# A change to a kernel

A Trainium2 kernel in Tile for eight cores. Each change is traced through the code before it is run; then its result is given, and at the end why.

## The inputs

From the reference program:

~~~python
D_MODEL = 1024
BATCH = 1
SEQ = 256
DEPTH = 1
CHUNK = 64
RNN_WIDTH = 1024
RNN_BLOCKS = 16
RNN_BLOCK_DIM = RNN_WIDTH // RNN_BLOCKS
CONV_WIDTH = 4
LRU_C = 8.0
FOX_HEADS = 16
FOX_HEAD_DIM = 64
FOX_WIDTH = FOX_HEADS * FOX_HEAD_DIM
QUERY_BLOCK = 128
N_BRANCHES = 2
IN_COLS = 2 * RNN_WIDTH + 3 * FOX_WIDTH + FOX_HEADS + N_BRANCHES * D_MODEL
N_EXPERTS = 32
TOP_K = 4
D_FF = 1024
SWIGLU_LIMIT = 7.0
SWIGLU_ALPHA = 1.702
RMS_EPS = 1e-6
kernel_name = "hybrid_rglru_fox_moe_block"
_drawn_inputs = setup_float32
def setup_float32(seed: int = 0) -> dict:
    key = jax.random.key(0)
    ks = jax.random.split(key, 24)
    f32 = jnp.float32
    nrm = lambda k, shape, scale: jax.random.normal(k, shape, f32) * scale
    u = jax.random.uniform(ks[9], (RNN_WIDTH,), f32, 0.9, 0.999)
    sig_l = u ** (1.0 / LRU_C)
    lru_lambda = jnp.log(sig_l) - jnp.log1p(-sig_l)
    return {
        "x": nrm(ks[0], (BATCH, SEQ, D_MODEL), 1.0),
        "g_mix": 1.0 + nrm(ks[1], (D_MODEL,), 0.02),
        "w_in": nrm(ks[2], (D_MODEL, IN_COLS), D_MODEL ** -0.5),
        "conv_w": nrm(ks[3], (CONV_WIDTH, RNN_WIDTH), CONV_WIDTH ** -0.5),
        "conv_b": nrm(ks[4], (RNN_WIDTH,), 0.01),
        "w_rg": nrm(ks[5], (RNN_BLOCKS, RNN_BLOCK_DIM, RNN_BLOCK_DIM), RNN_BLOCK_DIM ** -0.5),
        "b_rg": nrm(ks[6], (RNN_WIDTH,), 0.01),
        "w_ig": nrm(ks[7], (RNN_BLOCKS, RNN_BLOCK_DIM, RNN_BLOCK_DIM), RNN_BLOCK_DIM ** -0.5),
        "b_ig": nrm(ks[8], (RNN_WIDTH,), 0.01),
        "lru_lambda": lru_lambda,
        "b_f": 2.0 + nrm(ks[10], (FOX_HEADS,), 0.1),
        "w_lru_out": nrm(ks[11], (RNN_WIDTH, D_MODEL), RNN_WIDTH ** -0.5),
        "w_fox_out": nrm(ks[12], (FOX_WIDTH, D_MODEL), FOX_WIDTH ** -0.5),
        "w_o": nrm(ks[13], (D_MODEL, D_MODEL), D_MODEL ** -0.5),
        "g_ffn": 1.0 + nrm(ks[14], (D_MODEL,), 0.02),
        "w_router": nrm(ks[15], (D_MODEL, N_EXPERTS), D_MODEL ** -0.5),
        "b_router": nrm(ks[16], (N_EXPERTS,), 0.01),
        "w_gate_up": nrm(ks[17], (N_EXPERTS, D_MODEL, 2 * D_FF), D_MODEL ** -0.5),
        "b_gate_up": nrm(ks[18], (N_EXPERTS, 2 * D_FF), 0.01),
        "w_down": nrm(ks[19], (N_EXPERTS, D_FF, D_MODEL), D_FF ** -0.5),
        "b_down": nrm(ks[20], (N_EXPERTS, D_MODEL), 0.01),
        "g_final": 1.0 + nrm(ks[21], (D_MODEL,), 0.02),
    }
def setup_float32(seed=0):
    import zlib
    import numpy as np
    out = dict(_drawn_inputs(seed))
    spreads = {}
    factors = {'b_rg': 26.616, 'b_ig': 25.74, 'b_gate_up': 8.0, 'b_down': 8.0, 'g_final': 20.972}
    for name, (base, spread) in spreads.items():
        noise = np.random.default_rng([zlib.crc32(name.encode()), seed]).standard_normal(out[name].shape)
        drawn = base * np.exp(spread * noise) if base else spread * noise
        out[name] = __import__('jax').numpy.asarray(drawn.astype(out[name].dtype))
    for name, factor in factors.items():
        out[name] = (out[name] * factor).astype(out[name].dtype)
    return out
def setup_inputs():
    return {k: jnp.asarray(v).astype(jnp.bfloat16) for k, v in setup_float32(0).items()}
~~~

## The kernel

This version passes the check below. Lines that stand in the diff are not repeated here, as marked.

~~~python
import numpy as np
import ml_dtypes
import concourse.bass as bass
import concourse.tile as tile
from concourse import mybir
_N_CORES = 8
_ALL = ("core_a", "core_b", "hbm")
# ... lines 8 to 17 stand in the diff
        "conv_w": (None, _ALL),
        "conv_b": (_ALL,),
        "w_rg": (_ALL, None, None),
        "b_rg": (_ALL,),
        "w_ig": (_ALL, None, None),
        "b_ig": (_ALL,),
        "lru_lambda": (_ALL,),
        "b_f": (_ALL,),
        "w_lru_out": (None, _ALL),
        "w_fox_out": (None, _ALL),
        "w_o": (_ALL, None),
        "w_gate_up": (_ALL, None, None),
        "b_gate_up": (_ALL, None),
        "w_down": (_ALL, None, None),
# ... lines 32 to 52 stand in the diff
    groups = [list(range(_N_CORES))]
# ... lines 54 to 71 stand in the diff
            sems=7,
        ) as cc:
# ... lines 74 to 211 stand in the diff
    V.tensor_scalar(sp4, sp, 4.0, None, ALU.mult)
# ... lines 213 to 240 stand in the diff
    pk = proj("k")
    V.tensor_copy(kT[:], pk[:])
    plx = proj("lx")
    xpad = sb.tile([128, 260], F32, name="xpad")
    V.memset(xpad[:, 0:4], 0.0)
    S.copy(xpad[:, 4:260], plx[:])
    xc = sb.tile([128, 256], F32, name="xc")
# ... lines 248 to 255 stand in the diff
    thr = sb.tile([128, 256], F32, name="thr", tag="s1")
    thi = sb.tile([128, 256], F32, name="thi", tag="s2")
    S.activation(thr[:], pg[:, 0, :], ACT.Tanh, bias=hbr, scale=0.5)
    S.activation(thi[:], pg[:, 1, :], ACT.Tanh, bias=hbi, scale=0.5)
    av = sb.tile([128, 256], F32, name="av", tag="s3")
    tl = sb.tile([128, 256], F32, name="tl", tag="s4")
    S.activation(av[:], thr[:], ACT.Exp, bias=nsp4, scale=nsp4)
    S.activation(tl[:], thr[:], ACT.Tanh, bias=sp4, scale=sp4)
# ... lines 264 to 269 stand in the diff
    S.copy(zg[:], plg[:])
    S.activation(z2[:], plg[:], ACT.Square)
    V.tensor_scalar(z2[:], z2[:], 0.044715, 1.0, ALU.mult, ALU.add)
# ... lines 273 to 346 stand in the diff
            T.matmul(pAB[:, i, :], w[:, k, :], y[:, k, :], start=(k == 0), stop=(k == 7))
# ... lines 348 to 356 stand in the diff
            T.matmul(pp2[:], mg[:, h * 128:h * 128 + 128], wo[:, n * 512:n * 512 + 512], start=True, stop=True)
            if n:
                S.mul(part[:, h, n * 512:n * 512 + 512], pp2[:], 0.5)
# ... lines 360 to 365 stand in the diff
            for h in range(2):
                T.matmul(b[32 * q:32 * q + 32, :], sel[h], r[:, h, q * 256:q * 256 + 256],
                         start=(h == 0), stop=(h == 1), tile_position=(0, 32 * q))
# ... lines 369 to 392 stand in the diff
            T.matmul(plo[:], xt[:, f, q * 32:q * 32 + 32], wrg[:, q * 2 + f, :],
                     start=(q == 0 and f == 0), stop=(q == 3 and f == 1))
    lg = sb.tile([32, 32], F32, name="lg")
    V.scalar_tensor_tensor(lg[:], plo[:], rs2[0:32, :], brb[:], ALU.mult, ALU.add)
    t8 = sb.tile([32, 8], F32, name="t8")
    V.max(t8[:], lg[:])
    r8 = sb.tile([32, 8], F32, name="r8")
    V.memset(r8[:], -3.0e38)
    V.tensor_copy(r8[:, 0:4], t8[:, 0:4])
    lr = sb.tile([32, 32], F32, name="lr")
    V.match_replace(lr[:], r8[:], lg[:], -3.0e38)
    mk = sb.tile([32, 32], F32, name="mk")
    V.tensor_tensor(mk[:], lr[:], lg[:], ALU.not_equal)
    nm = sb.tile([32, 3], F32, name="nm")
    V.tensor_scalar(nm[:, 0:1], t8[:, 0:1], -1.0, None, ALU.mult)
    e4 = sb.tile([32, 4], F32, name="e4")
    S.activation(e4[:], t8[:, 0:4], ACT.Exp, bias=nm[:, 0:1], accum_out=nm[:, 1:2])
    ew = sb.tile([32, 32], F32, name="ew")
    S.activation(ew[:], lg[:], ACT.Exp, bias=nm[:, 0:1])
    V.reciprocal(nm[:, 2:3], nm[:, 1:2])
    wt = sb.tile([32, 32], F32, name="wt")
    V.scalar_tensor_tensor(wt[:], ew[:], nm[:, 2:3], mk[:], ALU.mult, ALU.mult)
    bcast(Wl[:], wt[:], 4, rearrange="R (h j) (S e) -> S (R j) (h e)", sizes={"h": 2, "e": 4, "S": 8})
# ... lines 416 to 422 stand in the diff
    P = sb.tile([128, 2, 4, CAP], BF, name="P", tag="s4")
# ... lines 424 to 430 stand in the diff
            for h in range(2):
                T.matmul(b[:, f, :], tall[:, d2 * 2 + h, f * 128:f * 128 + 128], P[:, h, :, :],
                         start=(h == 0), stop=(h == 1))
        if d2 % 2:
            S.copy(tg[:, d2 * 2:d2 * 2 + 2, :], b[:])
        else:
            V.tensor_copy(tg[:, d2 * 2:d2 * 2 + 2, :], b[:])
    Pw = sb.tile([128, 2, 4, CAP], BF, name="Pw", tag="s5")
    for h in range(2):
        V.tensor_tensor(Pw[:, h, :, :], P[:, h, :, :],
                        Wl[:, 4 * h:4 * h + 4].unsqueeze(2).broadcast_to([128, 4, CAP]), ALU.mult)
# ... lines 442 to 498 stand in the diff
            b = bank([128, 512], F32, "cmb")
            T.matmul(b[:], WT[:, h, :], bdn[:, ns], start=True, stop=False)
            for pi in range(2):
                T.matmul(b[:], Gm[:, pi, h, :], ys[pi][:, ns], start=False, stop=(pi == 1))
            if n:
# ... lines 504 to 518 stand in the diff
~~~

## The check

Each version is built for the chip and then run in the instruction-level simulator with its race detector on. The run must end, and the outputs must be finite and agree with the reference within bounds. A version can fail by a data race, a semaphore race, a deadlock, NaN or inf, wrong values, a read of memory that it has not written, or a refusal by the build. The simulator fills memory that was never written with NaN and refuses most reads of bytes that still belong to an earlier tile. Tile gives a tile its slot at its first write; tiles of one tag take their slots in the order in which the code first writes them, while other ready work may be reordered; a deadlock over slots is found when the kernel is built.

## Change 1, to the kernel above

~~~diff
--- before.py
+++ after.py
@@ -8,10 +8,12 @@
 ACT = mybir.ActivationFunctionType
 ALU = mybir.AluOpType
 BF = mybir.dt.bfloat16
+FH = mybir.dt.float16
 F32 = mybir.dt.float32
+I32 = mybir.dt.int32
 AX = mybir.AxisListType
 CAP = 64
-NCH = 25
+NCH = 28
 EPS = 1e-6
 def input_shard_spec() -> dict[str, tuple]:
     return {
@@ -32,21 +34,13 @@
         "b_down": (_ALL, None),
     }
 def _constants():
-    c = np.zeros((128, 1152), np.float32)
-    p = np.arange(128)
-    c[:, 0:128] = np.eye(128)
-    c[:, 128:256] = np.where(p[None, :] <= p[:, None], 0.0, -1e30)
-    c[:, 256:384] = p[:, None] < p[None, :]
+    c = np.zeros((9, 128, 64), np.float32)
     for h in range(2):
         for j in range(16):
             for r in range(8):
-                c[r * 16 + j, 384 + 32 * h + h * 16 + j] = 1.0
-    c[:, 448:576] = (p[:, None] % 32) == (p[None, :] % 32)
-    c[:, 576:640] = np.arange(64)[None, :]
-    c[:, 640:768] = 1.0
-    c[0:4, 768:896] = (p[None, :] // 32) == np.arange(4)[:, None]
-    c[0:4, 896:1152] = (np.arange(256)[None, :] // 64) == np.arange(4)[:, None]
-    return c.astype(ml_dtypes.bfloat16)
+                c[0, r * 16 + j, 32 * h + h * 16 + j] = 1.0
+                c[1 + r, r * 16 + j, 32 * h + h * 16 + j] = 1.0
+    return c.reshape(9 * 128, 64).astype(ml_dtypes.bfloat16)
 def kernel(tc: tile.TileContext, ins: dict, outs: list) -> None:
     nc = tc.nc
     out = outs[0]
@@ -54,18 +48,17 @@
     cdram = nc.inline_tensor(_constants(), name="consts")
     with (
         tc.sbuf_pool(name="sb", bufs=1) as sb,
-        tc.sbuf_pool(name="wch", bufs=NCH) as wgu_pool,
+        tc.sbuf_pool(name="wch", bufs=NCH) as wpool,
         tc.sbuf_pool(name="work", bufs=2) as wk,
         tc.psum_pool(name="ps", bufs=8) as ps,
     ):
         def bank(shape, dt=F32, name="b"):
             return ps.tile(shape, dt, name=name, tag="bank")
-        Ylru = sb.tile([128, 8, 256], BF, name="Ylru")
-        Yfox = sb.tile([128, 8, 256], BF, name="Yfox")
-        rx2 = sb.tile([128, 2, 1024], BF, name="rx2")
-        tall = sb.tile([128, 8, 256], BF, name="tall")
+        Ylru = sb.tile([128, 8, 256], FH, name="Ylru")
+        Yfox = sb.tile([128, 8, 256], FH, name="Yfox")
+        rx2 = sb.tile([128, 2, 1024], FH, name="rx2")
+        tall = sb.tile([128, 8, 256], FH, name="tall")
         Wl = sb.tile([128, 8], F32, name="Wl")
-        rfin, fin = rx2, Ylru
         with tc.collective(
             replica_groups=groups,
             shared_outs=[t[:] for t in (Ylru, Yfox, rx2, tall, Wl)],
@@ -74,138 +67,183 @@
             def bcast(dst, src, k, **pat):
                 inc = cc.remote_dma_broadcast_einops(dst, src, remote_sem=cc.sems[k], **pat)
                 cc.wait_inc(cc.sems[k], inc, acquire=[dst])
-            _body(tc, nc, ins, out, cdram, sb, wgu_pool, wk, bank, bcast,
-                  Ylru, Yfox, rx2, tall, Wl, rfin, fin)
-def _body(tc, nc, ins, out, cdram, sb, wgu_pool, wk, bank, bcast,
-          Ylru, Yfox, rx2, tall, Wl, rfin, fin):
+            _body(tc, nc, ins, out, cdram, sb, wpool, wk, bank, bcast, Ylru, Yfox, rx2, tall, Wl)
+def _body(tc, nc, ins, out, cdram, sb, wpool, wk, bank, bcast, Ylru, Yfox, rx2, tall, Wl):
     V, S, T, G = nc.vector, nc.scalar, nc.tensor, nc.gpsimd
     pid_sp = nc.sync.snap(nc.sync.partition_id())
-    pid_act = nc.scalar.snap(nc.scalar.partition_id())
-    loads = []
+    chunks = []
     def stream(dst, src, depth=3):
         d = nc.sync.dma_start(out=dst, in_=src)
-        if len(loads) >= depth:
+        if len(chunks) >= depth:
             tc.add_manual_dep(
-                d.ins, loads[-depth].ins.name,
+                d.ins, chunks[-depth].ins.name,
                 mybir.DependencyInfo(mybir.DependencyClass.Sync, mybir.DependencyReason.DATA),
                 reason="bounded loads in flight")
-        loads.append(d)
-        return d
+        chunks.append(d)
     xs = sb.tile([128, 2, 1024], BF, name="xs", tag="A4")
     xv = ins["x"].rearrange("b (h p) d -> p (b h) d", p=128)
+    prm = sb.tile([24, 128], BF, name="prm")
     for h in range(2):
         nc.sync.dma_start(out=xs[:, h, :], in_=xv[:, h, :])
-    cst = sb.tile([128, 1152], BF, name="cst")
-    nc.scalar.dma_start(out=cst[:], in_=cdram[:])
-    prm = sb.tile([16, 128], BF, name="prm")
     nc.scalar.dma_start(out=prm[0:8, :], in_=ins["g_mix"].rearrange("(k p) -> k p", p=128))
     nc.scalar.dma_start(out=prm[8:12, :], in_=ins["conv_w"][:, :])
     for i, n in enumerate(("conv_b", "b_rg", "b_ig", "lru_lambda")):
         nc.scalar.dma_start(out=prm[12 + i:13 + i, :], in_=ins[n].rearrange("(o p) -> o p", o=1))
+    nc.scalar.dma_start(out=prm[16:24, :], in_=ins["g_ffn"].rearrange("(k p) -> k p", p=128))
     winv = ins["w_in"].rearrange("(k p) n -> p k n", p=128)
     wf = sb.tile([128, 8, 2], BF, name="wf")
-    nc.sync.dma_start(out=wf[:], in_=winv[:, :, bass.ds(pid_sp * 2 + 5120, 2)])
     w_sec = {}
-    for n, o in (("q", 2048), ("k", 3072), ("lx", 0), ("lg", 1024), ("gl", 5136), ("gf", 6160), ("v", 4096)):
+    def load_sec(n, o):
         w_sec[n] = sb.tile([128, 8, 128], BF, name="w_" + n, tag="w_" + n)
         nc.sync.dma_start(out=w_sec[n][:], in_=winv[:, :, bass.ds(pid_sp * 128 + o, 128)])
+    nc.sync.dma_start(out=wf[:], in_=winv[:, :, bass.ds(pid_sp * 2 + 5120, 2)])
     bfr = sb.tile([2, 1], BF, name="bfr")
-    nc.scalar.dma_start(out=bfr[:], in_=ins["b_f"].rearrange("(p o) -> p o", o=1))
-    bd = sb.tile([128, 2, 128], BF, name="bd")
-    G.memset(bd[:], 0.0)
+    nc.sync.dma_start(out=bfr[:], in_=ins["b_f"].rearrange("(p o) -> p o", o=1))
+    load_sec("q", 2048)
+    load_sec("k", 3072)
+    load_sec("lx", 0)
+    wgt = sb.tile([128, 2, 64], BF, name="wgt")
     for gi, n in enumerate(("w_rg", "w_ig")):
-        for b in range(2):
-            nc.scalar.dma_start(out=bd[64 * b:64 * b + 64, gi, 64 * b:64 * b + 64], in_=ins[n][b, :, :])
+        nc.sync.dma_start(out=wgt[:, gi, :], in_=ins[n].rearrange("b i j -> (b i) j"))
+    load_sec("v", 4096)
+    load_sec("lg", 1024)
+    load_sec("gl", 5136)
+    load_sec("gf", 6160)
+    sels = sb.tile([128, 2, 64], BF, name="sels")
+    nc.sync.dma_start(out=sels[:, 0, :], in_=cdram[0:128, :])
+    nc.sync.dma_start(out=sels[:, 1, :], in_=cdram[bass.ds(pid_sp * 128 + 128, 128), :])
     wlo = sb.tile([128, 8, 128], BF, name="wlo")
     wfo = sb.tile([128, 8, 128], BF, name="wfo")
     wo = sb.tile([128, 1024], BF, name="wo")
     stream(wlo[:], ins["w_lru_out"].rearrange("(p k) n -> p k n", k=8))
     stream(wfo[:], ins["w_fox_out"].rearrange("(p k) n -> p k n", k=8))
     stream(wo[:], ins["w_o"][:, :])
-    xo = sb.tile([128, 256], BF, name="xo")
-    xov = ins["x"].rearrange("b (h s) (q f) -> q (b h) s f", h=2, q=4)
-    for q in range(4):
-        for h in range(2):
-            nc.scalar.dma_start(
-                out=xo[q * 32 + h * 16:q * 32 + h * 16 + 16, :],
-                in_=xov[q, h, bass.ds(pid_act * 16, 16), :])
     gq = sb.tile([4, 2, 256], BF, name="gq")
-    nc.scalar.dma_start(out=gq[:, 0, :], in_=ins["g_ffn"].rearrange("(q f) -> q f", q=4))
-    nc.scalar.dma_start(out=gq[:, 1, :], in_=ins["g_final"].rearrange("(q f) -> q f", q=4))
+    nc.sync.dma_start(out=gq[:, 0, :], in_=ins["g_ffn"].rearrange("(q f) -> q f", q=4))
+    nc.sync.dma_start(out=gq[:, 1, :], in_=ins["g_final"].rearrange("(q f) -> q f", q=4))
     brr = sb.tile([1, 32], BF, name="brr")
-    nc.scalar.dma_start(out=brr[:], in_=ins["b_router"].rearrange("(o e) -> o e", o=1))
+    nc.sync.dma_start(out=brr[:], in_=ins["b_router"].rearrange("(o e) -> o e", o=1))
     wr = sb.tile([128, 8, 32], BF, name="wr")
-    nc.scalar.dma_start(out=wr[:], in_=ins["w_router"].rearrange("(k p) e -> p k e", p=128))
-    gfr = sb.tile([8, 128], BF, name="gfr")
-    nc.scalar.dma_start(out=gfr[:], in_=ins["g_ffn"].rearrange("(k p) -> k p", p=128))
+    nc.sync.dma_start(out=wr[:], in_=ins["w_router"].rearrange("(k p) e -> p k e", p=128))
     bgu = sb.tile([4, 2048], BF, name="bgu")
-    nc.scalar.dma_start(out=bgu[:], in_=ins["b_gate_up"][:, :])
+    nc.sync.dma_start(out=bgu[:], in_=ins["b_gate_up"][:, :])
     bdn = sb.tile([4, 1024], BF, name="bdn")
-    nc.scalar.dma_start(out=bdn[:], in_=ins["b_down"][:, :])
+    nc.sync.dma_start(out=bdn[:], in_=ins["b_down"][:, :])
     wgu, wdn = [None] * 4, [None] * 4
     guv = ins["w_gate_up"].rearrange("e (k p) n -> e p k n", p=128)
     dnv = ins["w_down"].rearrange("e (k p) n -> e p k n", p=128)
     def chunk(src):
-        t = wgu_pool.tile([128, 2048], BF, name="wch", tag="wch")
+        t = wpool.tile([128, 2048], BF, name="wch", tag="wch")
         stream(t[:], src)
         return t
     def load_gu(e):
         wgu[e] = [chunk(guv[e, :, k, :]) for k in range(8)]
     def load_dn(e):
         wdn[e] = [chunk(dnv[e, :, k:k + 2, :]) for k in range(0, 8, 2)]
-    load_gu(0); load_gu(1); load_dn(0)
-    ident, maskb, tri = cst[:, 0:128], cst[:, 128:256], cst[:, 256:384]
-    sel = [cst[:, 384:416], cst[:, 416:448]]
-    ones = cst[:, 640:768]
-    qsel = cst[0:4, 768:896]
-    onesrow = cst[0:1, 640:768]
-    esel4 = cst[0:4, 896:1152]
+    load_gu(0)
+    load_gu(1)
+    load_dn(0)
+    load_dn(1)
+    onesb = sb.tile([128, 128], BF, name="onesb")
+    ident = sb.tile([128, 128], BF, name="ident")
+    identh = sb.tile([128, 128], FH, name="identh")
     identf = sb.tile([128, 128], F32, name="identf")
-    V.tensor_copy(identf[:], ident)
+    tri = sb.tile([128, 128], BF, name="tri")
+    maskb = sb.tile([128, 128], BF, name="maskb")
+    iota = sb.tile([128, CAP], F32, name="iota")
+    bd = sb.tile([128, 2, 128], BF, name="bd")
+    qT = sb.tile([128, 2, 256], FH, name="qT")
+    V.memset(onesb[:], 1.0)
+    G.affine_select(ident[:], onesb[:], pattern=[[-1, 128]], compare_op=ALU.is_equal, fill=0.0, base=0,
+                    channel_multiplier=1)
+    G.affine_select(tri[:], onesb[:], pattern=[[1, 128]], compare_op=ALU.is_gt, fill=0.0, base=0,
+                    channel_multiplier=-1)
+    V.tensor_copy(identh[:], ident[:])
+    V.tensor_copy(identf[:], ident[:])
+    G.tensor_scalar(maskb[:], tri[:], -1e30, None, ALU.mult)
+    G.memset(bd[:], 0.0)
+    G.memset(qT[:], 0.0)
+    G.iota(iota[:], pattern=[[1, CAP]], base=-1000, channel_multiplier=0, allow_small_or_imprecise_dtypes=True)
+    ones = onesb[:]
+    onesrow = onesb[0:1, :]
+    sel = [sels[:, 0, 0:32], sels[:, 0, 32:64]]
+    own = [sels[:, 1, 0:32], sels[:, 1, 32:64]]
     m32 = sb.tile([128, 128], F32, name="m32")
-    V.tensor_copy(m32[:], cst[:, 448:576])
-    iota = sb.tile([128, 64], F32, name="iota")
-    V.tensor_scalar(iota[:], cst[:, 576:640], -1000.0, None, ALU.add)
-    esel = sb.tile([2, 2, 128], F32, name="esel")
-    for h in range(2):
-        V.tensor_scalar(esel[:, h, :], cst[0:2, 640:768], identf[0:2, h:h + 1], None, ALU.mult)
+    id32 = sb.tile([32, 4, 32], BF, name="id32")
+    V.tensor_copy(id32[:], ident[0:32, 0:32].unsqueeze(1).broadcast_to([32, 4, 32]))
+    pm = bank([128, 128], F32, "pm")
+    T.matmul(pm[:], id32[:], id32[:], start=True, stop=True)
+    S.copy(m32[:], pm[:])
+    qsel = sb.tile([4, 4, 32], BF, name="qsel")
+    V.tensor_copy(qsel[:], ident[0:4, 0:4].unsqueeze(2).broadcast_to([4, 4, 32]))
     onesf = sb.tile([2, 256], F32, name="onesf")
     V.memset(onesf[:], 1.0)
-    pp = bank([128, 16], BF, "pp")
-    T.transpose(pp[:], prm[:], ident[0:16, 0:16])
-    par = sb.tile([128, 16], F32, name="par")
+    pp = bank([128, 24], BF, "pp")
+    T.transpose(pp[:], prm[:], ident[0:24, 0:24])
+    par = sb.tile([128, 24], F32, name="par")
     V.tensor_copy(par[:], pp[:])
-    epst = sb.tile([128, 1], F32, name="epst")
-    V.memset(epst[:], EPS)
-    def rsqrt(dst, ssq):
-        S.activation(dst, ssq, ACT.Ln, bias=epst[:], scale=1.0 / 1024)
-        S.activation(dst, dst, ACT.Exp, scale=-0.5)
-    hT = sb.tile([128, 8, 256], BF, name="hT")
+    def rsqrt_mean(dst, ssq, n, tg):
+        m = sb.tile([128, n], F32, name="nm_" + tg)
+        a = sb.tile([128, n], F32, name="na_" + tg)
+        V.tensor_scalar(m[:], ssq, 1.0 / 1024, EPS, ALU.mult, ALU.add)
+        V.tensor_scalar(a[:].bitcast(I32), m[:].bitcast(I32), 1, None, ALU.logical_shift_right)
+        V.tensor_scalar(dst.bitcast(I32), a[:].bitcast(I32), -1.0, float(0x5F3759DF), ALU.mult, ALU.add)
+        for _ in range(3):
+            if n == 1:
+                V.scalar_tensor_tensor(a[:], dst, dst, m[:], ALU.mult, ALU.mult)
+            else:
+                V.tensor_tensor(a[:], dst, dst, ALU.mult)
+                V.tensor_tensor(a[:], a[:], m[:], ALU.mult)
+            V.tensor_scalar(a[:], a[:], -0.5, 1.5, ALU.mult, ALU.add)
+            V.tensor_tensor(dst, dst, a[:], ALU.mult)
+    hT = sb.tile([128, 8, 256], FH, name="hT")
     st = sb.tile([128, 4], F32, name="st")
-    xn = sb.tile([128, 2, 1024], BF, name="xn", tag="B4")
+    xn = sb.tile([128, 2, 1024], FH, name="xn", tag="B4")
     junk = sb.tile([128, 1024], BF, name="junk")
     for h in range(2):
         S.activation(junk[:], xs[:, h, :], ACT.Square, accum_out=st[:, h:h + 1])
-        rsqrt(st[:, 2 + h:3 + h], st[:, h:h + 1])
+    rsqrt_mean(st[:, 2:4], st[:, 0:2], 2, "a")
+    for h in range(2):
         V.tensor_scalar(xn[:, h, :], xs[:, h, :], st[:, 2 + h:3 + h], None, ALU.mult)
-        pt = bank([128, 8, 128], BF, "pt")
+        pt = bank([128, 8, 128], FH, "pt")
         for k in range(8):
-            T.transpose(pt[:, k, :], xn[:, h, k * 128:k * 128 + 128], ident)
-        V.tensor_tensor(hT[:, :, h * 128:h * 128 + 128], pt[:],
-                        par[:, 0:8].unsqueeze(2).broadcast_to([128, 8, 128]), ALU.mult)
+            T.transpose(pt[:, k, :], xn[:, h, k * 128:k * 128 + 128], identh[:])
+        V.tensor_tensor(hT[:, 0:5, h * 128:h * 128 + 128], pt[:, 0:5, :],
+                        par[:, 0:5].unsqueeze(2).broadcast_to([128, 5, 128]), ALU.mult)
+        for k in range(5, 8):
+            S.mul(hT[:, k, h * 128:h * 128 + 128], pt[:, k, :], par[:, k:k + 1])
+    def proj(n):
+        b = bank([128, 256], F32, "pj_" + n)
+        for k in range(8):
+            T.matmul(b[:], w_sec[n][:, k, :], hT[:, k, :], start=(k == 0), stop=(k == 7))
+        return b
+    bff = sb.tile([2, 1], F32, name="bff")
+    V.tensor_copy(bff[:], bfr[:])
+    pf = bank([2, 256], F32, "pf")
+    for k in range(8):
+        T.matmul(pf[:], wf[:, k, :], hT[:, k, :], start=(k == 0), stop=(k == 7))
+    fz = sb.tile([2, 256], F32, name="fz")
+    fa = sb.tile([2, 256], F32, name="fa")
+    ncl = sb.tile([2, 256], F32, name="ncl")
     sm = sb.tile([128, 16], F32, name="sm")
     ab, ee, w1, d1, z0, nu, de, sp, sp4, nsp4, hbr, hbi = (sm[:, i:i + 1] for i in range(12))
     lam = par[:, 15:16]
     V.scalar_tensor_tensor(ab, lam, -1.0, lam, ALU.mult, ALU.max)
     S.activation(ee, ab, ACT.Exp, scale=-1.0)
     V.tensor_scalar(w1, ee, 1.0, None, ALU.add)
+    V.tensor_scalar(fz[:], pf[:], bff[:], -1.0, ALU.add, ALU.mult)
+    V.scalar_tensor_tensor(fa[:], fz[:], -1.0, fz[:], ALU.mult, ALU.max)
+    S.activation(fa[:], fa[:], ACT.Exp, scale=-1.0)
+    S.activation(fa[:], fa[:], ACT.Ln, bias=1.0)
+    S.activation(nu, w1, ACT.Ln)
+    V.scalar_tensor_tensor(fz[:], fz[:], 0.0, fa[:], ALU.max, ALU.add)
+    V.tensor_tensor_scan(ncl[:], onesf[:], fz[:], 0.0, ALU.mult, ALU.add)
     V.tensor_scalar(d1, w1, -1.0, None, ALU.add)
     V.tensor_scalar(z0, d1, 0.0, None, ALU.is_equal)
-    S.activation(nu, w1, ACT.Ln)
+    V.tensor_add(de, d1, z0)
+    V.reciprocal(de, de)
     V.tensor_add(nu, nu, z0)
-    V.tensor_add(de, d1, z0)
     V.tensor_tensor(nu, nu, ee, ALU.mult)
-    V.reciprocal(de, de)
     V.tensor_tensor(nu, nu, de, ALU.mult)
     V.tensor_scalar(sp, lam, -1.0, 0.0, ALU.mult, ALU.max)
     V.tensor_add(sp, sp, nu)
@@ -213,28 +251,7 @@
     V.tensor_scalar(nsp4, sp, -4.0, None, ALU.mult)
     V.tensor_scalar(hbr, par[:, 13:14], 0.5, None, ALU.mult)
     V.tensor_scalar(hbi, par[:, 14:15], 0.5, None, ALU.mult)
-    bff = sb.tile([2, 1], F32, name="bff")
-    V.tensor_copy(bff[:], bfr[:])
-    def proj(n):
-        b = bank([128, 256], F32, "pj_" + n)
-        for k in range(8):
-            T.matmul(b[:], w_sec[n][:, k, :], hT[:, k, :], start=(k == 0), stop=(k == 7))
-        return b
-    pf = bank([2, 256], F32, "pf")
-    for k in range(8):
-        T.matmul(pf[:], wf[:, k, :], hT[:, k, :], start=(k == 0), stop=(k == 7))
-    fz = sb.tile([2, 256], F32, name="fz")
-    fa = sb.tile([2, 256], F32, name="fa")
-    ncl = sb.tile([2, 256], F32, name="ncl")
-    V.tensor_scalar(fz[:], pf[:], bff[:], -1.0, ALU.add, ALU.mult)
-    S.activation(fa[:], fz[:], ACT.Abs)
-    S.activation(fa[:], fa[:], ACT.Exp, scale=-1.0)
-    S.activation(fa[:], fa[:], ACT.Ln, bias=1.0)
-    V.scalar_tensor_tensor(fz[:], fz[:], 0.0, fa[:], ALU.max, ALU.add)
-    V.tensor_tensor_scan(ncl[:], onesf[:], fz[:], 0.0, ALU.mult, ALU.add)
-    qT = sb.tile([128, 2, 256], BF, name="qT")
-    G.memset(qT[:], 0.0)
-    kT = sb.tile([128, 256], BF, name="kT")
+    kT = sb.tile([128, 256], FH, name="kT")
     pq = proj("q")
     for h in range(2):
         S.mul(qT[64 * h:64 * h + 64, h, :], pq[64 * h:64 * h + 64, :], 0.125)
@@ -248,8 +265,11 @@
     V.tensor_scalar(xc[:], xpad[:, 1:257], par[:, 8:9], par[:, 12:13], ALU.mult, ALU.add)
     for j in range(1, 4):
         V.scalar_tensor_tensor(xc[:], xpad[:, 1 + j:257 + j], par[:, 8 + j:9 + j], xc[:], ALU.mult, ALU.add)
-    xcb = sb.tile([128, 256], BF, name="xcb")
+    xcb = sb.tile([128, 256], FH, name="xcb")
     V.tensor_copy(xcb[:], xc[:])
+    for b in range(2):
+        bs = slice(64 * b, 64 * b + 64)
+        G.tensor_copy(bd[bs, :, bs], wgt[bs, :, :])
     pg = bank([128, 2, 256], F32, "pg")
     for gi in range(2):
         T.matmul(pg[:, gi, :], bd[:, gi, :], xcb[:], start=True, stop=True)
@@ -264,6 +284,13 @@
     a2 = sb.tile([128, 256], F32, name="a2", tag="s5")
     V.tensor_tensor(a2[:], av[:], av[:], ALU.mult)
     V.scalar_tensor_tensor(a2[:], a2[:], 1.0, tl[:], ALU.add, ALU.mult)
+    vv = sb.tile([128, 2, 128], FH, name="vv")
+    pv = bank([128, 2, 128], F32, "pv")
+    for h in range(2):
+        for k in range(8):
+            T.matmul(pv[:, h, :], hT[:, k, h * 128:h * 128 + 128], w_sec["v"][:, k, :],
+                     start=(k == 0), stop=(k == 7))
+    V.tensor_copy(vv[:], pv[:])
     plg = proj("lg")
     zg = sb.tile([128, 256], F32, name="zg")
     z2 = sb.tile([128, 256], F32, name="z2")
@@ -273,74 +300,62 @@
     V.tensor_tensor(z2[:], z2[:], zg[:], ALU.mult)
     S.activation(z2[:], z2[:], ACT.Tanh, scale=0.7978845608028654)
     V.scalar_tensor_tensor(zg[:], z2[:], 1.0, zg[:], ALU.add, ALU.mult)
+    V.tensor_scalar(a2[:], a2[:], 0.0, None, ALU.max)
+    S.activation(a2[:], a2[:], ACT.Sqrt)
+    V.scalar_tensor_tensor(thi[:], thi[:], 1.0, xc[:], ALU.add, ALU.mult)
+    V.scalar_tensor_tensor(a2[:], a2[:], 0.5, thi[:], ALU.mult, ALU.mult)
+    hr = sb.tile([128, 256], F32, name="hr", tag="s6")
+    V.tensor_tensor_scan(hr[:], av[:], a2[:], 0.0, ALU.mult, ALU.add)
+    ylru = sb.tile([128, 256], FH, name="ylru")
+    V.scalar_tensor_tensor(ylru[:], hr[:], 0.5, zg[:], ALU.mult, ALU.mult)
+    bcast(Ylru[:], ylru[:], 0, repeat="R (j k) t -> S (R j) k t", sizes={"k": 8})
+    ats = sb.tile([128, 2, 3, 2], F32, name="ats")
+    pbs = []
+    for qt in range(2):
+        kl = 128 * (qt + 1)
+        pb = sb.tile([128, 2, 256], FH, name=f"pb{qt}")
+        pe = sb.tile([128, 2, 256], F32, name="pe", tag="pe")
+        for h in range(2):
+            pS = bank([128, 256], F32, f"pS{qt}{h}")
+            T.matmul(pS[:, 0:kl], qT[:, h, qt * 128:qt * 128 + 128], kT[:, 0:kl], start=True, stop=False)
+            T.matmul(pS[:, 0:kl], identf[0:2, h:h + 1].broadcast_to([2, 128]), ncl[:, 0:kl], start=False, stop=False)
+            T.matmul(pS[:, kl - 128:kl], ident[:], maskb[:], start=False, stop=True)
+            V.tensor_reduce(ats[:, qt, 0, h:h + 1], pS[:, 0:kl], AX.X, ALU.max, negate=True)
+            S.activation(pe[:, h, 0:kl], pS[:, 0:kl], ACT.Exp, bias=ats[:, qt, 0, h:h + 1],
+                         accum_out=ats[:, qt, 1, h:h + 1])
+        V.reciprocal(ats[:, qt, 2, :], ats[:, qt, 1, :])
+        for h in range(2):
+            V.tensor_scalar(pb[:, h, 0:kl], pe[:, h, 0:kl], ats[:, qt, 2, h:h + 1], None, ALU.mult)
+        pbs.append(pb)
+    PT = sb.tile([128, 2, 3, 128], FH, name="PT")
+    pPT = bank([128, 2, 3, 128], FH, "pPT")
+    for h in range(2):
+        T.transpose(pPT[:, h, 0, :], pbs[0][:, h, 0:128], identh[:])
+        T.transpose(pPT[:, h, 1, :], pbs[1][:, h, 0:128], identh[:])
+        T.transpose(pPT[:, h, 2, :], pbs[1][:, h, 128:256], identh[:])
+    V.tensor_copy(PT[:], pPT[:])
+    py = bank([128, 256], F32, "py")
+    for h in range(2):
+        hs = slice(64 * h, 64 * h + 64)
+        T.matmul(py[hs, :], vv[:, 0, hs], PT[:, h, 0:2, :], start=True, stop=False)
+        T.matmul(py[hs, 128:256], vv[:, 1, hs], PT[:, h, 2, :], start=False, stop=True)
+    yfox = sb.tile([128, 256], FH, name="yfox")
+    V.tensor_copy(yfox[:], py[:])
+    bcast(Yfox[:], yfox[:], 1, repeat="R (j k) t -> S (R j) k t", sizes={"k": 8})
     thg = sb.tile([128, 2, 256], F32, name="thg")
     for i, n in enumerate(("gl", "gf")):
         pgt = proj(n)
         S.activation(thg[:, i, :], pgt[:], ACT.Tanh, scale=0.5)
-    V.tensor_scalar(a2[:], a2[:], 1e-30, None, ALU.max)
-    S.activation(a2[:], a2[:], ACT.Ln)
-    S.activation(a2[:], a2[:], ACT.Exp, scale=0.5)
-    V.scalar_tensor_tensor(thi[:], thi[:], 1.0, xc[:], ALU.add, ALU.mult)
-    V.scalar_tensor_tensor(a2[:], a2[:], 0.5, thi[:], ALU.mult, ALU.mult)
-    hr = sb.tile([128, 256], F32, name="hr", tag="s6")
-    V.tensor_tensor_scan(hr[:], av[:], a2[:], 0.0, ALU.mult, ALU.add)
-    ylru = sb.tile([128, 256], BF, name="ylru")
-    V.scalar_tensor_tensor(ylru[:], hr[:], 0.5, zg[:], ALU.mult, ALU.mult)
-    bcast(Ylru[:], ylru[:], 0, repeat="R (j k) t -> S (R j) k t", sizes={"k": 8})
-    vv = sb.tile([128, 2, 128], BF, name="vv")
-    pv = bank([128, 2, 128], F32, "pv")
-    for h in range(2):
-        for k in range(8):
-            T.matmul(pv[:, h, :], hT[:, k, h * 128:h * 128 + 128], w_sec["v"][:, k, :],
-                     start=(k == 0), stop=(k == 7))
-    S.copy(vv[:], pv[:])
-    ats = sb.tile([128, 2, 3, 2], F32, name="ats")
-    pbs = []
-    for qt in range(2):
-        kl = 128 * (qt + 1)
-        pS = [bank([128, 256], F32, f"pS{qt}{h}") for h in range(2)]
-        for h in range(2):
-            T.matmul(pS[h][:, 0:kl], qT[:, h, qt * 128:qt * 128 + 128], kT[:, 0:kl], start=True, stop=False)
-            T.matmul(pS[h][:, 0:kl], esel[:, h, :], ncl[:, 0:kl], start=False, stop=False)
-            T.matmul(pS[h][:, kl - 128:kl], ident, maskb, start=False, stop=True)
-            V.tensor_reduce(ats[:, qt, 0, h:h + 1], pS[h][:, 0:kl], AX.X, ALU.max, negate=True)
-        pb = sb.tile([128, 2, 256], BF, name=f"pb{qt}")
-        for h in range(2):
-            S.activation(pb[:, h, 0:kl], pS[h][:, 0:kl], ACT.Exp, bias=ats[:, qt, 0, h:h + 1],
-                         accum_out=ats[:, qt, 1, h:h + 1])
-        V.reciprocal(ats[:, qt, 2, :], ats[:, qt, 1, :])
-        for h in range(2):
-            V.tensor_scalar(pb[:, h, 0:kl], pb[:, h, 0:kl], ats[:, qt, 2, h:h + 1], None, ALU.mult)
-        pbs.append(pb)
-    pPT = bank([128, 2, 3, 128], BF, "pPT")
-    for h in range(2):
-        T.transpose(pPT[:, h, 0, :], pbs[0][:, h, 0:128], ident)
-        T.transpose(pPT[:, h, 1, :], pbs[1][:, h, 0:128], ident)
-        T.transpose(pPT[:, h, 2, :], pbs[1][:, h, 128:256], ident)
-    PT = sb.tile([128, 2, 3, 128], BF, name="PT")
-    V.tensor_copy(PT[:], pPT[:])
-    py = bank([128, 256], F32, "py")
-    for h in range(2):
-        hs = slice(64 * h, 64 * h + 64)
-        T.matmul(py[hs, :], vv[:, 0, hs], PT[:, h, 0:2, :], start=True, stop=False)
-        T.matmul(py[hs, 128:256], vv[:, 1, hs], PT[:, h, 2, :], start=False, stop=True)
-    yfox = sb.tile([128, 256], BF, name="yfox")
-    V.tensor_copy(yfox[:], py[:])
-    bcast(Yfox[:], yfox[:], 1, repeat="R (j k) t -> S (R j) k t", sizes={"k": 8})
     pgb = bank([128, 2, 256], F32, "pgb")
-    T.matmul(pgb[:], qsel, gq[:], start=True, stop=True)
+    T.matmul(pgb[:], qsel[:], gq[:], start=True, stop=True)
     gqb = sb.tile([128, 2, 256], F32, name="gqb", tag="w_lg")
     S.copy(gqb[:], pgb[:])
     pbr = bank([32, 32], F32, "pbr")
     T.matmul(pbr[:], onesrow[:, 0:32], brr[:], start=True, stop=True)
     brb = sb.tile([32, 32], F32, name="brb")
     S.copy(brb[:], pbr[:])
-    pgr = bank([128, 8], BF, "pgr")
-    T.transpose(pgr[:], gfr[:], ident[0:8, 0:8])
-    gfc = sb.tile([128, 8], F32, name="gfc")
-    V.tensor_copy(gfc[:], pgr[:])
     wrg = sb.tile([128, 8, 32], F32, name="wrg", tag="s1")
-    V.tensor_tensor(wrg[:], wr[:], gfc[:].unsqueeze(2).broadcast_to([128, 8, 32]), ALU.mult)
+    V.tensor_tensor(wrg[:], wr[:], par[:, 16:24].unsqueeze(2).broadcast_to([128, 8, 32]), ALU.mult)
     pAB = bank([128, 2, 256], F32, "pAB")
     for i, (w, y) in enumerate(((wlo, Ylru), (wfo, Yfox))):
         for k in range(8):
@@ -348,9 +363,9 @@
     mm = sb.tile([128, 2, 256], F32, name="mm", tag="w_lx")
     for i in range(2):
         V.scalar_tensor_tensor(mm[:, i, :], thg[:, i, :], 1.0, pAB[:, i, :], ALU.add, ALU.mult)
-    mg = sb.tile([128, 256], BF, name="mg")
+    mg = sb.tile([128, 256], FH, name="mg")
     V.tensor_tensor(mg[:], mm[:, 0, :], mm[:, 1, :], ALU.add)
-    part = sb.tile([128, 2, 1024], BF, name="part", tag="A4")
+    part = sb.tile([128, 2, 1024], FH, name="part", tag="B4")
     for h in range(2):
         for n in range(2):
             pp2 = bank([128, 512], F32, "pp2")
@@ -360,6 +375,13 @@
             else:
                 V.tensor_scalar(part[:, h, n * 512:n * 512 + 512], pp2[:], 0.5, None, ALU.mult)
     bcast(rx2[:], part[:], 2, rearrange="R (S j) h d -> S (R j) h d")
+    pxo = bank([128, 256], F32, "pxo")
+    for q in range(4):
+        for h in range(2):
+            T.matmul(pxo[32 * q:32 * q + 32, :], own[h], xs[:, h, q * 256:q * 256 + 256],
+                     start=(h == 0), stop=(h == 1), tile_position=(0, 32 * q))
+    xo = sb.tile([128, 256], F32, name="xo", tag="s6")
+    S.copy(xo[:], pxo[:])
     def rank_sum(r):
         b = bank([128, 256], F32, "rs")
         for q in range(4):
@@ -369,24 +391,24 @@
         return b
     stat = sb.tile([128, 8], F32, name="stat")
     junk2 = sb.tile([128, 256], F32, name="junk2")
-    def rstd_of(x, c):
+    def rstd_of(x, c, tg):
         S.activation(junk2[:], x, ACT.Square, accum_out=stat[:, c:c + 1])
         b = bank([128, 1], F32, "rq")
         T.matmul(b[:], m32[:], stat[:, c:c + 1], start=True, stop=True)
-        rsqrt(stat[:, c + 1:c + 2], b[:])
+        rsqrt_mean(stat[:, c + 1:c + 2], b[:], 1, tg)
         return stat[:, c + 1:c + 2]
     prs = rank_sum(rx2)
     x2 = sb.tile([128, 256], F32, name="x2")
     V.tensor_tensor(x2[:], prs[:], xo[:], ALU.add)
-    rs2 = rstd_of(x2[:], 0)
-    tq = sb.tile([128, 256], BF, name="tq")
+    rs2 = rstd_of(x2[:], 0, "b")
+    tq = sb.tile([128, 256], FH, name="tq")
     V.scalar_tensor_tensor(tq[:], x2[:], rs2, gqb[:, 0, :], ALU.mult, ALU.mult)
     bcast(tall[:], tq[:], 3, repeat="R (g j) f -> S (R j) g f", sizes={"g": 8})
     pxt = bank([128, 2, 128], F32, "pxt")
     for f in range(2):
         T.transpose(pxt[:, f, :], x2[:, f * 128:f * 128 + 128], identf[:])
     xt = sb.tile([128, 2, 128], F32, name="xt", tag="s3")
-    V.tensor_copy(xt[:], pxt[:])
+    S.copy(xt[:], pxt[:])
     plo = bank([32, 32], F32, "plo")
     for q in range(4):
         for f in range(2):
@@ -416,7 +438,7 @@
     mb = sb.tile([128, 8], BF, name="mb")
     V.tensor_scalar(mb[:], Wl[:], 0.0, None, ALU.is_gt)
     ppos = bank([128, 8], F32, "ppos")
-    T.matmul(ppos[:], tri, mb[:], start=True, stop=False)
+    T.matmul(ppos[:], tri[:], mb[:], start=True, stop=False)
     T.matmul(ppos[:, 4:8], ones, mb[:, 0:4], start=False, stop=True)
     pos = sb.tile([128, 8], F32, name="pos")
     V.scalar_tensor_tensor(pos[:], mb[:], -1000.0, ppos[:], ALU.mult, ALU.add)
@@ -424,7 +446,7 @@
     for h in range(2):
         V.tensor_tensor(P[:, h, :, :], iota[:].unsqueeze(1).broadcast_to([128, 4, CAP]),
                         pos[:, 4 * h:4 * h + 4].unsqueeze(2).broadcast_to([128, 4, CAP]), ALU.is_equal)
-    tg = sb.tile([128, 8, 256], BF, name="tg", tag="B4")
+    tg = sb.tile([128, 8, 256], FH, name="tg", tag="A4")
     for d2 in range(4):
         b = bank([128, 2, 256], F32, "ptg")
         for f in range(2):
@@ -442,57 +464,63 @@
     pG = bank([128, 2, 2, 128], BF, "pG")
     for pi in range(2):
         for h in range(2):
-            T.transpose(pG[:, pi, h, :], Pw[:, h, 2 * pi:2 * pi + 2, :], ident)
-    Gm = sb.tile([128, 2, 2, 128], BF, name="Gm", tag="s6")
+            T.transpose(pG[:, pi, h, :], Pw[:, h, 2 * pi:2 * pi + 2, :], ident[:])
+    Gm = sb.tile([128, 2, 2, 128], BF, name="Gm", tag="s1")
     V.tensor_scalar(Gm[:], pG[:], 0.5, None, ALU.mult)
     wlb = sb.tile([128, 8], BF, name="wlb")
     V.tensor_copy(wlb[:], Wl[:])
     pWT = bank([4, 2, 128], BF, "pWT")
     for h in range(2):
-        T.transpose(pWT[:, h, :], wlb[:, 4 * h:4 * h + 4], ident)
+        T.transpose(pWT[:, h, :], wlb[:, 4 * h:4 * h + 4], ident[:])
     WT = sb.tile([4, 2, 128], BF, name="WT")
     V.tensor_copy(WT[:], pWT[:])
-    ys = []
-    rest = {0: (lambda: load_dn(1), lambda: load_gu(2)), 1: (lambda: load_dn(2),), 2: (lambda: load_gu(3), lambda: load_dn(3))}
-    for pi in range(2):
-        hh = []
-        for e in (2 * pi, 2 * pi + 1):
-            for f in rest.get(e, ()):
-                f()
-            es = slice(CAP * e, CAP * e + CAP)
-            bs = []
-            for half in range(2):
-                b = bank([128, 8, CAP], F32, f"gu{half}")
-                for m in range(8):
-                    c = half * 1024 + m * 128
-                    T.matmul(b[:, m, :], bgu[:, c:c + 128], esel4[:, CAP * e:CAP * e + CAP], start=True, stop=False)
-                    for k in range(8):
-                        T.matmul(b[:, m, :], wgu[e][k][:, c:c + 128], tg[:, k, es], start=False, stop=(k == 7))
-                bs.append(b)
-            ga = wk.tile([128, 8, CAP], BF, name="ga")
-            th = wk.tile([128, 8, CAP], BF, name="th")
-            up = wk.tile([128, 8, CAP], BF, name="up")
-            he = wk.tile([128, 8, CAP], BF, name="he")
-            V.tensor_scalar(ga[:], bs[0][:], 7.0, None, ALU.min)
-            S.activation(th[:], ga[:], ACT.Tanh, scale=0.851)
-            V.tensor_scalar(up[:], bs[1][:], 7.0, -7.0, ALU.min, ALU.max)
-            V.scalar_tensor_tensor(ga[:], th[:], 1.0, ga[:], ALU.add, ALU.mult)
-            V.scalar_tensor_tensor(he[:], up[:], 1.0, ga[:], ALU.add, ALU.mult)
-            hh.append(he)
-        y = sb.tile([128, 1024], BF, name=f"y{pi}", tag=("w_q", "w_k")[pi])
+    def gate_up(e):
+        es = slice(CAP * e, CAP * e + CAP)
+        bs = []
+        oneh = ident[0:4, e:e + 1].broadcast_to([4, CAP])
+        for half in range(2):
+            b = bank([128, 8, CAP], F32, f"gu{half}")
+            for m in range(8):
+                c = half * 1024 + m * 128
+                T.matmul(b[:, m, :], bgu[:, c:c + 128], oneh, start=True, stop=False)
+                for k in range(8):
+                    T.matmul(b[:, m, :], wgu[e][k][:, c:c + 128], tg[:, k, es], start=False, stop=(k == 7))
+            bs.append(b)
+        ga = wk.tile([128, 8, CAP], BF, name="ga")
+        th = wk.tile([128, 8, CAP], BF, name="th")
+        up = wk.tile([128, 8, CAP], BF, name="up")
+        he = sb.tile([128, 8, CAP], FH, name=f"he{e}")
+        V.tensor_scalar(ga[:], bs[0][:], 7.0, None, ALU.min)
+        S.activation(th[:], ga[:], ACT.Tanh, scale=0.851)
+        V.tensor_scalar(up[:], bs[1][:], 7.0, -7.0, ALU.min, ALU.max)
+        V.scalar_tensor_tensor(ga[:], th[:], 1.0, ga[:], ALU.add, ALU.mult)
+        V.scalar_tensor_tensor(he[:], up[:], 1.0, ga[:], ALU.add, ALU.mult)
+        return he
+    ys = [sb.tile([128, 1024], BF, name=f"y{pi}", tag=("w_q", "w_k")[pi]) for pi in range(2)]
+    def down(pi, hh):
         for n in range(2):
             b = bank([128, 512], F32, "dn")
             for i in range(2):
                 e = 2 * pi + i
                 for m in range(8):
-                    T.matmul(b[64 * i:64 * i + 64, :], hh[i][:, m, :], wdn[e][m // 2][:, (m % 2) * 1024 + n * 512:(m % 2) * 1024 + n * 512 + 512],
+                    T.matmul(b[64 * i:64 * i + 64, :], hh[i][:, m, :],
+                             wdn[e][m // 2][:, (m % 2) * 1024 + n * 512:(m % 2) * 1024 + n * 512 + 512],
                              start=(m == 0), stop=(m == 7), tile_position=(0, 64 * i))
             if n:
-                S.copy(y[:, n * 512:n * 512 + 512], b[:])
+                S.copy(ys[pi][:, n * 512:n * 512 + 512], b[:])
             else:
-                V.tensor_copy(y[:, n * 512:n * 512 + 512], b[:])
-        ys.append(y)
-    pf2 = sb.tile([128, 2, 1024], BF, name="pf2", tag="A4")
+                V.tensor_copy(ys[pi][:, n * 512:n * 512 + 512], b[:])
+    load_gu(2)
+    h0 = gate_up(0)
+    load_gu(3)
+    h1 = gate_up(1)
+    down(0, (h0, h1))
+    load_dn(2)
+    h2 = gate_up(2)
+    load_dn(3)
+    h3 = gate_up(3)
+    down(1, (h2, h3))
+    pf2 = sb.tile([128, 2, 1024], FH, name="pf2", tag="B4")
     for n in range(2):
         for h in range(2):
             ns = slice(n * 512, n * 512 + 512)
@@ -504,15 +532,16 @@
                 S.copy(pf2[:, h, ns], b[:])
             else:
                 V.tensor_copy(pf2[:, h, ns], b[:])
-    bcast(rfin[:], pf2[:], 5, rearrange="R (S j) h d -> S (R j) h d")
-    prf = rank_sum(rfin)
+    bcast(rx2[:], pf2[:], 5, rearrange="R (S j) h d -> S (R j) h d")
+    prf = rank_sum(rx2)
     x3 = sb.tile([128, 256], F32, name="x3", tag="s2")
     V.tensor_tensor(x3[:], prf[:], x2[:], ALU.add)
-    rs3 = rstd_of(x3[:], 2)
+    rs3 = rstd_of(x3[:], 2, "c")
     oq = sb.tile([128, 256], BF, name="oq")
     V.scalar_tensor_tensor(oq[:], x3[:], rs3, gqb[:, 1, :], ALU.mult, ALU.mult)
-    bcast(fin[:], oq[:], 6, repeat="R (g j) f -> S (R j) g f", sizes={"g": 8})
-    finv = fin[:].rearrange("p (q h) f -> p q h f", h=2)
+    fin = Ylru[:].bitcast(BF)
+    bcast(fin, oq[:], 6, repeat="R (g j) f -> S (R j) g f", sizes={"g": 8})
+    finv = fin.rearrange("p (q h) f -> p q h f", h=2)
     ov = out.rearrange("b (h p) (q f) -> p (b h) q f", h=2, q=4)
     for h in range(2):
         (nc.sync, nc.scalar)[h].dma_start(out=ov[:, h, :, :], in_=finv[:, :, h, :])
~~~

### Trace

1. Hunks in order.
- Header: `FH`, `I32`, `NCH` from 25 to 28.
- `_constants`: nine blocks of 128x64.
- `kernel`: four shared buffers become fp16; `rfin` and `fin` go.
- Loads: most move to the sync queue; `prm` grows to 24 rows; `wgt` and `sels` are new; `cst`, `xo` by DMA and `gfr` go; `load_dn(1)` moves up.
- Constants are built by GpSimd, VectorE and one matmul into `pm`.
- `rsqrt_mean` replaces Ln/Exp; `xn`, `hT`, `pt` become fp16.
- The `pf` block and `bd` fill move; `vv` moves up; `Sqrt`; attention gains `pe`.
- Tags: `part` and `pf2` A4 to B4, `tg` B4 to A4, `xo` on s6, `Gm` s6 to s1.
- `pxo` is new; the experts split into `gate_up` and `down`, with `he0`..`he3` in `sb`; `fin` is a bitcast of `Ylru`.

2. Selectors. `c[1 + r, r * 16 + j, 32 * h + h * 16 + j]` is block 1+r of 9. The slice `pid_sp * 128 + 128` starts at 128 for core 0 and at 1024 for core 7, ending at 1152 = 9*128. The largest column is 32+16+15 = 63. `pxo` row 32q+16h+j receives token 128h+16·pid+j, the same layout as the old `xo` DMA. Each quadrant of the bank has its own start/stop pair. Closed.

3. Built constants. `ident` keeps 1 where p-j = 0. `tri` keeps 1 where j-p > 0, which is the old p < j. `maskb` is `tri` times -1e30, hence 0 for j <= p. `iota` is -1000+j. `id32` times itself over K=32 gives 1 where m%32 = n%32, the old `m32`. `qsel[k,q,i]` is ident[k,q]. `oneh` is 1 on row e, the old `esel4` slice. `identf[0:2, h:h+1].broadcast_to([2, 128])` equals `esel`, and both operands there are fp32. Every value matches.

4. Parameters. `prm` rows 0:8, 8:12, 12..15 and 16:24 are all written by DMA before the transpose with `ident[0:24, 0:24]`. `lam = par[:, 15:16]` still reads `lru_lambda`, and columns 16:24 are g_ffn, as `wrg` wants. `bd` is zeroed, then both diagonal blocks are filled from `wgt`, whose rows are (b i). Each GpSimd core handles its own partitions in both instructions. No unwritten byte is read.

5. `rsqrt_mean`. Does int arithmetic through fp32 harm the seed? The shifted pattern is near 5e8 and 0x5F3759DF is about 1.6e9; fp32 rounding costs at most about 64 units in the integer, a tiny relative error in the seed, and the result stays below 2^31. Three Newton steps, a = -0.5·m·y²+1.5, reduce 3% far below 1e-6. m is at least about 1e-6, so it is positive. In the n=1 form the first step is `dst * dst * m`, as required. Closed.

6. Other numerics. `fa` is max(-fz, fz), an absolute value. `de` and `nu` take `z0` after it is computed. `a2` is clamped at 0 before `Sqrt`, so no negative input arises. fp16 holds the normalised activations, and `he` is at most about 8·2·7 = 112. `pb0` is read only in columns 0:128, which are written. No value fault appears.

7. PSUM. `pt` is 8·128·2 = 2048 bytes and `pPT` is 1536. VectorE reads `pt[:, 0:5, :]` and ScalarE `pt[:, 5:8, :]` from one bank; reads of one bank by two engines collide according to the Trainium skill (PSUM — Partial Sum Buffer), but Tile serialises same-bank pairs within a tensor. Transposes have input and output dtypes alike. Matmuls now mix bf16 and fp16, for example `w_sec[n]` with `hT`; the Trainium skill does not say that such a pair is refused. It remains an uncertainty.

8. Tags. A4: `xs` is last read by the `pxo` matmuls, then `tg` is written. B4: `xn`, `part`, `pf2`; each predecessor has its last read earlier in the code. s6: `hr` is read by `ylru`, then `xo`. s1: `thr`, `wrg` (last read by `plo`), `Gm`. No reader of an old tile needs its successor.

9. Chunk slots. gu(0), gu(1), dn(0), dn(1) are chunks 1..24. gu(2) takes 25..32; 29..32 wait for four chunks of gu(0), released by `gate_up(0)`, whose inputs precede them on the sync queue. gu(3), 33..40, waits for gu(0) and the first half of gu(1). dn(2), 41..44, takes the rest of gu(1). dn(3), 45..48, waits on dn(0), read in `down(0, ...)`, which needs only dn(0) and dn(1). No cycle, provided `he0` and `he1` have separate slots by name.

10. Remote writes. The final broadcast into `fin` lands over `Ylru`. A sender reaches it only after this core's `part` and later broadcasts arrived, and those follow `pAB`. `rx2` is refilled by a sender that needed this core's `tq`, which follows `rank_sum(rx2)`. Semaphore indices 0..6 are unchanged. No new race.

11. Space, since three 4096-byte chunks are added. Bytes per partition in the new version, padded to 32:
- four shared buffers and `Wl`: 16416; `wch` 28·4096 = 114688; A4 and B4 8192. Sum 139296.
- `prm` 256, `wf` 32, seven `w_*` 14336, `bfr` 32, `wgt` 256, `sels` 256, `wlo`/`wfo`/`wo` 6144: 160608.
- `gq` 1024, `brr` 64, `wr` 512, `bgu` 4096, `bdn` 2048: 168352.
- `onesb` to `qT` 3584, then `m32`, `id32`, `qsel`, `onesf`, `par` 2144: 174080.
- norm scratch 192, `hT` 4096, `st` 32, `junk` 2048: 180448.
- `bff`, `fz`, `fa`, `ncl`, `sm`, `kT` 3680; `xpad`, `xc`, `xcb` 2592; s1..s6 6144: 192864.
- `vv`, `zg`, `z2`, `ylru` 3072; `ats` 64; `pb0`, `pb1` 2048; `pe` 2048; `PT`, `yfox`, `thg` 4096: 204192.
- `brb`, `mg` 640; `stat`, `junk2`, `x2`, `tq` 2592; router tiles 768; `mb`, `pos`, `wlb`, `WT` 608: 208800.
- `ga`, `th`, `up` twice 6144; `he0`..`he3` 4096; `oq` 512: 219552.

12. Against the limit. The Trainium skill (SBUF — State Buffer) gives 224 KiB less 16 KiB of descriptor scratch, about 208 KiB = 212992. The total is 6560 over. Cross-check by difference: +12288 chunks, -2304 `cst`, +512 `wgt`/`sels`, -512 `xo`, -256 `gfr`, +1280 masks, -1024 `esel`, +512 `id32`/`qsel`, +192 norms, +2048 `pe`, +2048 `he`, -32 `gfc` = +14752. The earlier version is then 204800, which fits with 8192 spare, consistent with its passing. If `he` and `pb` each shared one slot, the saving would be 4096, still over the limit. No printed line shrinks the scratch.

13. Weighing. Dependencies, values and slots close. The space total exceeds the stated usable SBUF on every schedule and is met at build, before anything runs. The mixed 16-bit matmul operands are a lesser build uncertainty. The remaining doubt is whether the 16 KiB scratch is actually withheld; with all 224 KiB (229376) the tiles would fit. The forecast is a refusal for lack of space.

Verdict before the run: the build refuses it (chance of passing: 35 in 100).

### Result

The version was refused by the build.

~~~text
ValueError: Not enough space for pool "wch" with 112 kb per partition, max_allocated=0 in MemoryType.SB. There was 111.4375 kb per partition left
Pool allocated at kernel.py:62
~~~

## Trying a fix

Steps 11 and 12 found it: with `NCH = 28`, `wch` takes 112 kb and 111.4375 are left, 576 bytes short. If `work`'s 6144 bytes come on top, 6720 are missing. Retagging `pe`, `thg` and `he0`..`he3` onto dead slots frees 8192 and keeps 28 chunks.

~~~diff
--- before.py
+++ after.py
@@ -315,5 +315,5 @@
         kl = 128 * (qt + 1)
         pb = sb.tile([128, 2, 256], FH, name=f"pb{qt}")
-        pe = sb.tile([128, 2, 256], F32, name="pe", tag="pe")
+        pe = sb.tile([128, 2, 256], F32, name="pe", tag="w_q")
         for h in range(2):
             pS = bank([128, 256], F32, f"pS{qt}{h}")
@@ -343,5 +343,5 @@
     V.tensor_copy(yfox[:], py[:])
     bcast(Yfox[:], yfox[:], 1, repeat="R (j k) t -> S (R j) k t", sizes={"k": 8})
-    thg = sb.tile([128, 2, 256], F32, name="thg")
+    thg = sb.tile([128, 2, 256], F32, name="thg", tag="w_k")
     for i, n in enumerate(("gl", "gf")):
         pgt = proj(n)
@@ -490,5 +490,5 @@
         th = wk.tile([128, 8, CAP], BF, name="th")
         up = wk.tile([128, 8, CAP], BF, name="up")
-        he = sb.tile([128, 8, CAP], FH, name=f"he{e}")
+        he = sb.tile([128, 8, CAP], FH, name=f"he{e}", tag=("w_v", "w_gl", "w_gf", "s6")[e])
         V.tensor_scalar(ga[:], bs[0][:], 7.0, None, ALU.min)
         S.activation(th[:], ga[:], ACT.Tanh, scale=0.851)
~~~

The trace's total falls from 219552 to 211360, below 212992. Each borrowed slot is large enough: `w_q` holds `pe` then `y0`, `w_k` holds `thg` then `y1`, and `he3` follows `xo`. Every earlier tile's last reader needs nothing from its successor, so no slot cycle forms. The refusal came before any run, so the mixed 16-bit matmuls and the new GpSimd constants may still hide a fault; that is the main remaining risk. Chance of passing: 70 in 100.

The patched version passed the check.

The run confirms that the retagged `sb` leaves room for 28 chunks and that no slot deadlock or race is reported; the patched version was not run on a chip. The patch cures the fault. Tested only together, the three hunks add slot waits, such as `thg` behind `proj("k")`.

## Why change 1 failed

The rule comes from the message and a skill page: the pools together must fit in usable SBUF, about 208 KiB per partition (SBUF — State Buffer: 224 KiB less 16 KiB of DMA scratch). Before the change, `NCH = 25` and a smaller `sb`, without `pe` and the four `he` tiles, kept the sum below it.

On a chip. The build refuses this version, so no program exists and nothing reaches a chip.

The trace in hindsight. Steps 11 and 12 decided it, and reached the true cause. Step 12 is likely short in "The total is 6560 over": at 208 KiB the message's remainder implies 98880 bytes taken, against 98720 in the printed `sb` tiles, so 160 bytes belong to something that no printed tile accounts for. The shortfall with `work` is then 6720, and the earlier version's "8192 spare" would be 8032 if it carried the same 160 bytes.

Step 4 is false in "Each GpSimd core handles its own partitions in both instructions": the cores of a GpSimd compute instruction are counted from the start partition of its operand, so in the copy for `b = 1` core 0 writes partitions 64 to 79 of `bd`, which core 4 cleared in `G.memset(bd[:], 0.0)`. That did not decide this result, and the patched version keeps the same lines.

The result settles step 13's doubt: the scratch is withheld, since 114112 bytes left plus the `sb` sum come near 212992, far from 229376. Step 7's mixed bf16 and fp16 operands stand in the patched version too, so the build accepts them.

To carry over. When a change raises a pool's `bufs` or adds tiles that take slots of their own, add up every pool in padded bytes per partition against about 208 KiB, including pools opened after the one that grew.
